# A change to a kernel

A Trainium2 kernel in raw Bass. Each change is traced through the code before it is run; then its result is given, and at the end why.

## The inputs

From the reference program:

~~~python
D_MODEL = 1024
BATCH = 1
SEQ = 512
DEPTH = 2
GRID_W = 64
CTX_LEN = 256
Q_BLOCK = 128
WINDOW = 128
ROPE_BASE = 10000.0
EPS = 1e-6
NEG_INF = -1e30
MLA_HEADS = 8
MLA_NOPE = 64
MLA_ROPE = 32
MLA_V = 64
MLA_Q_RANK = 256
MLA_KV_RANK = 256
GQA_HEADS = 8
GQA_KV_HEADS = 2
GQA_DIM = 64
WIN_HEADS = 8
WIN_KV_HEADS = 2
WIN_DIM = 64
CONV_CH = 512
CONV_K = 3
AB_MIX = MLA_HEADS * MLA_V + GQA_HEADS * GQA_DIM
AB_SPLIT = (MLA_Q_RANK, MLA_KV_RANK, MLA_ROPE,
            GQA_HEADS * GQA_DIM, GQA_KV_HEADS * GQA_DIM, GQA_KV_HEADS * GQA_DIM,
            AB_MIX)
AB_IN = sum(AB_SPLIT)
CD_MIX = WIN_HEADS * WIN_DIM + CONV_CH
CD_SPLIT = (WIN_HEADS * WIN_DIM, WIN_KV_HEADS * WIN_DIM, WIN_KV_HEADS * WIN_DIM,
            CONV_CH, CONV_CH, CONV_CH, CD_MIX)
CD_IN = sum(CD_SPLIT)
PLE_DIM = 256
HEAD_DIM = 128
MIX_WIDTH = D_MODEL
N_HEADS_A = MIX_WIDTH // (2 * HEAD_DIM)
A_QK_DIM = HEAD_DIM // 2
A_V_DIM = HEAD_DIM
N_HEADS_B = MIX_WIDTH // (2 * HEAD_DIM)
QBLK = 128
def setup_inputs(seed=0):
    out = dict(first_inputs(seed))
    for name, value in second_inputs(seed + 1).items():
        if name != "x":
            out[name + "_2"] = value
    return out
def setup_inputs(seed=0):
    import zlib
    import numpy as np
    out = dict(_drawn_inputs(seed))
    spreads = {}
    factors = {'mla_cq_gain': 8.0,
     'mla_ckv_gain': 3.149,
     'mla_q_gain': 8.0,
     'mla_k_gain': 8.0,
     'gqa_q_gain': 8.0,
     'gqa_k_gain': 8.0,
     'win_q_gain': 8.0,
     'win_k_gain': 8.0,
     'win_sink': 8.0,
     'norm_g_2': 5.91,
     'b_forget_2': 8.0,
     'qn_a_2': 8.0,
     'kn_a_2': 8.0,
     'qn_b_2': 8.0,
     'kn_b_2': 8.0,
     'lam_q1_2': 8.0,
     'lam_k1_2': 8.0,
     'lam_q2_2': 2.894,
     'subln_g_2': 8.0,
     'qn_c_2': 8.0,
     'kn_c_2': 8.0}
    for name, (base, spread) in spreads.items():
        noise = np.random.default_rng([zlib.crc32(name.encode()), seed]).standard_normal(out[name].shape)
        drawn = base * np.exp(spread * noise) if base else spread * noise
        out[name] = jnp.asarray(drawn.astype(out[name].dtype))
    for name, factor in factors.items():
        out[name] = (out[name] * factor).astype(out[name].dtype)
    return out
~~~

## The kernel

This version passes the check below. Parts that the changes do not touch are left out, as marked.

~~~python
import math
from contextlib import ExitStack
import numpy as np
import concourse.bass as bass
from concourse import mybir
F32 = mybir.dt.float32
F32R = mybir.dt.float32r
I32 = mybir.dt.int32
ACT = mybir.ActivationFunctionType
ALU = mybir.AluOpType
AX = mybir.AxisListType
P = 128
D = 1024
KT = D // P
NX, NC = 4, 2
# ... lines 16 to 19 left out
CW = 512
# ... lines 21 to 46 left out
        both = np.stack([np.cos(ang.astype(np.float64)), np.sin(ang.astype(np.float64))])
        both = both.reshape(2, NX, P, 2, half).transpose(2, 0, 1, 3, 4)
# ... lines 49 to 58 left out
    def chunk(self, name, w, tiles, lhs, evac, split=True, form="row", kts=KT, slabs=2):
# ... lines 60 to 68 left out
def build(nc, io, out, known):
# ... lines 70 to 76 left out
    def to(name, key, by=1):
        s = sem(name)
        counts[name] += by
        assert (name, key) not in noted, (name, key)
        noted[name, key] = counts[name]
        return s, by
    def at(name, key):
        if known is None:
            return sem(name), 1
        return sem(name), known[name, key]
    with ctx:
        def sb(name, shape, dt=F32):
            return ctx.enter_context(nc.sbuf_tensor(name, shape, dt))
        def same_place(*tensors):
# ... lines 91 to 96 left out
            ctx.enter_context(nc.sbuf_tensor(tensors[0][0][0] + "_place", [P, max(sizes) // 4], F32))
# ... lines 98 to 134 left out
        flog = sb("flog", [P, NX, 4])
        fneg = sb("fneg", [P, NX, 4])
        fexp = sb("fexp", [P, NX, 4])
# ... lines 138 to 143 left out
        hTh, hTl, h2h, buf4, h2l, buf5, cTh, cTl, mla_q = same_place(
# ... lines 145 to 160 left out
        colb, colc = buf6, buf3
        colh = cq[:, :, :].rearrange("p t n -> p (t n)")[:, 0:NX * CW].rearrange("p (c n) -> p c n", c=NX)
        colz = rz[:, 0:NX, CW:D]
        psum = ctx.enter_context(nc.psum_tensor("psum", [P, 8, 512], F32))
# ... lines 165 to 171 left out
        def f32(ap):
            return ap.bitcast(F32)
# ... lines 174 to 237 left out
        def modb_at(name, j):
            if name not in ("gqa", "mla") or j >= len(units_of(name)):
                return None
            n_, r = divmod(j + (len(units_of("gqa")) if name == "mla" else 0), 3)
            return (("product", "turn", None)[r], ST["modb"][n_]) if n_ < len(ST["modb"]) else None
# ... lines 243 to 251 left out
        turn = {
# ... lines 253 to 266 left out
        turns_at = {
            ("in1", 4, 3): [("c", 0, 2)], ("up", 0, 0): [("c", 2, 4)],
            ("out2", 0, 0): [("m2", 2, 4)],
            ("out2", 1, 2): [("h3", 0, 2)], ("out2", 1, 3): [("h3", 2, 4)],
# ... lines 271 to 280 left out
            for u in range(-1 if t_[0] == "h" else 0, 3):
                turns_at[name, 0, u] = [(t_, 2 * u + 2, 2 * u + 4, XT) if t_ == "h2" else (t_, 2 * u + 2, 2 * u + 4)]
        turns_at["in2", 0, 3] = [("h2", 0, 4, CT)]
# ... lines 284 to 291 stand in the diff
                   "ple3": "p3", "in4": "h4", "out4": "m4", "sig4": "g4", "ple4": "p4"}
        bank_of = {}
        for name in turn:
            for k in range(turn[name]["slabs"]):
                n_ = len(turn[name]["groups"])
                early = any(where[2] == -1 and item[0] == name and item[1] <= k < item[2]
                            for where, items in turns_at.items() for item in items)
                for i, g in enumerate(turn[name]["groups"]):
# ... lines 300 to 306 left out
        def units_of(name):
            if name in ("gqa", "mla"):
                return [(h, t) for h in range(8) for t in (0, 4, 1, 5, 2, 3)]
            if name == "diff":
                return [(2 * h + m, t) for h in range(4) for m in range(2) for t in (3, 0, 2, 1)]
            return [(h, t) for h in range(4 if name == "fox" else 8) for t in ((3, 0, 2, 1) if name != "win" else XT)]
        LAG = dict(gqa=1, mla=1, win=1, diff=2, fox=2, odd=2)
# ... lines 314 to 331 left out
        DV = dict(gqa=64, mla=64, win=64, diff=128, fox=128, odd=128)
# ... lines 333 to 371 left out
        def preps_of(name):
            out_, d = [], DK[name]
            qT, kT, _, _ = temps(name)
# ... lines 375 to 381 left out
                    for tiles in ([XT, CT] if wide or name == "win" else [XT]):
# ... lines 383 to 391 left out
        def prep_times(name):
            at_, preps = {}, preps_of(name)
            nxt = 0
            for p_ in preps:
                need = p_[1]
                if need == 0:
                    at_.setdefault(-1, []).append(p_)
                    continue
                heads = [h for h, _ in units_of(name)]
                h = heads[need]
                g = GROUP[name] if p_[0][0] == "k" else 1
                first = next(j for j, a in enumerate(heads) if a // g == h // g - 1) if True else 0
                when = max(nxt, first)
                when = min(when, need - 1)
# ... lines 406 to 411 stand in the diff
        def cols_of(name, t):
            return len(blocks_of(name, t)) * P
        def heads_view(ap, h):
# ... lines 415 to 497 left out
        def _(eng):
# ... lines 499 to 585 left out
            for t in XT:
                for j in range(2):
                    eng.wait_ge(*at(*summed("ple4", t, j)))
                eng.dma_start(out[0, t * P:(t + 1) * P, :], rx[:, t, :]).then_inc(*to("stored", t, 16))
            eng.wait_ge(*at("stored", XT[-1]))
        @block.tensor
        def _(eng):
            reader = {}
            def bank_free(b):
                if b in reader:
                    eng.wait_ge(*at(*reader[b]))
            def turn_group(name, k, g):
# ... lines 598 to 603 left out
                mm.then_inc(*to("turned", (name, k, g[0])))
                reader[b] = ("turn_lo", (name, k, g[0]))
            def product(c, operand_ready, groups_beside):
                hi, lo, slab0 = lhs_of[c["lhs"]]
                w = c["width"]
                for i, u in enumerate(c["units"]):
# ... lines 610 to 612 left out
                    groups, n_tiles = groups_beside(i), len(c["tiles"])
                    for n_, t in enumerate(c["tiles"]):
# ... lines 615 to 618 left out
                        for k in range(2):
                            slab = slab0 + u["k0"] + k
                            first, last_ = i == 0 and k == 0, end and k == 1
                            if c["form"] == "row":
                                a = (hi[:, slab, t * P:(t + 1) * P], lo[:, slab, t * P:(t + 1) * P])
                                ww = (whi[:, s, k, 0:w], wlo[:, s, k, 0:w])
                                dst = psum[:, b, 0:w]
                            else:
                                a = (whi[:, s, k, t * P:(t + 1) * P], wlo[:, s, k, t * P:(t + 1) * P])
                                ww = (hi[:, slab, 0:CW], lo[:, slab, 0:CW])
                                dst = psum[:, b, :]
                            eng.matmul(dst, a[0], ww[0], start=first, stop=False)
                            eng.matmul(dst, a[0], ww[1], start=False, stop=False)
                            mm = eng.matmul(dst, a[1], ww[0], start=False, stop=last_)
                        if end:
                            reader[b] = evac_of(c["name"], t)
                            mm.then_inc(*to("product", (c["name"], t)))
                        elif n_ == n_tiles - 1:
                            mm.then_inc(*to("product", ("unit", u["id"])))
                        for group in groups[n_:n_ + 1] if n_ < n_tiles - 1 else groups[n_:]:
                            turn_group(*group)
# ... lines 640 to 645 stand in the diff
                                continue
                            known_slabs.add((k, g[0]))
                            eng.wait_ge(*at("turn_lo", (operand[name], k, g[0])))
                def groups_at(ci, i):
                    return [(item[0], k, g) for item in turns_at.get((name, ci, i), []) for k, g in groups_of(*item)]
# ... lines 651 to 658 stand in the diff
                s = u["id"] % RAW
                eng.wait_ge(*at(f"load_w{s}", u["id"]))
                if n_ == 0:
                    bank_free(b)
                w_ = raw_of(u)
                for k in range(u["slabs"]):
                    mm = eng.matmul(psum[0:2, b, 0:c["width"]], silu_c[:, u["k0"] + k:16:8], w_[:, k, :],
                                    start=n_ == k == 0, stop=u["k0"] + k == KT - 1)
                mm.then_inc(*to("unit_used", u["id"]))
                reader[b] = ("mod_rows", c["name"])
            def turn_modulation(c):
                b = c["bank"]
                eng.wait_ge(*at("mod_rows", c["name"]))
                bank_free(b)
                for f in range(c["width"] // P):
                    mm = eng.transpose(psum[:, b, 2 * f:2 * f + 2], gate[0:2, c["row"], f * P:(f + 1) * P], ident[0:2, 0:2])
                mm.then_inc(*to("mod_turned", c["name"]))
                reader[b] = evac_of(c["name"], 0)
            def spread_gates(i, streams):
                eng.wait_ge(*at("evac_dve", (last_of_mod[i]["name"], 0)))
                for s in streams:
                    for j in range(2):
# ... lines 681 to 685 left out
                        mm.then_inc(*to("spread", (i, s, j)))
                        reader[b] = ("spread_copied", (i, s, j))
            def running_sums():
                eng.wait_ge(*at("vector", ("flog",)))
                eng.wait_ge(*at("load_tri", 0))
                bank_free(7)
                for t in XT:
                    for b in range(t + 1):
                        mm = eng.matmul(psum[:, 7, t * 4:t * 4 + 4], tri if b == t else ones, fneg[:, b, :],
                                        start=b == 0, stop=b == t)
                mm.then_inc(*to("cumsum", 0))
                reader[7] = ("vector", ("fcum",))
            def attention(name, ready):
                qT, kT, pr, prT = temps(name)
                units, preps = units_of(name), prep_times(name)
                dk, dv = DK[name], DV[name]
                n_units = len(units)
                def prep(p_):
                    key, _, rows, tiles, _, d = p_
                    b = prep_bank(name, p_)
                    bank_free(b)
# ... lines 707 to 713 stand in the diff
                    prep(p_)
                waited = set()
                lag = LAG[name]
                for j in range(n_units + lag + 1):
                    if j < n_units:
                        h, t = units[j]
# ... lines 720 to 726 stand in the diff
                        ks = kT[0:dk, (h // GROUP[name]) % 2, :]
                        if name in ("gqa", "mla"):
                            spans = [(0, 512, 0), (512, 768, 0)] if t < NX else [(512, 768, 512)]
                            spans = [(a, b, a - o) for a, b, o in spans]
                        elif name == "win":
                            lo_, hi_ = max(t - 1, 0), min(t + 2, NX)
# ... lines 733 to 737 left out
                        for a, b, c0 in spans:
                            dst = psum_flat[:, s0 * 512 + c0:s0 * 512 + c0 + b - a]
                            mm = eng.matmul(dst, q_, ks[:, a:b], start=True, stop=name != "fox")
                            if name == "fox":
                                mm = eng.matmul(dst, fq[:, h % 2, t * P:(t + 1) * P], fk[:, h % 2, a:b], start=False, stop=True)
                        mm.then_inc(*to("scores", (name, j)))
                        reader[s0] = ("exps", (name, j))
# ... lines 745 to 751 stand in the diff
                    if lag <= j < n_units + lag:
                        i = j - lag
                        nb = len(blocks_of(name, units[i][1]))
                        eng.wait_ge(*at("exps", (name, i)))
                        for b0, bk in ((0, 4), (4, 5)):
                            if b0 >= nb:
                                continue
                            bank_free(bk)
                            for b in range(b0, min(b0 + 4, nb)):
                                mm = eng.transpose(psum[:, bk, (b - b0) * P:(b - b0 + 1) * P], pr[:, i % 2, b * P:(b + 1) * P], ident[:, :])
                            mm.then_inc(*to("probs_turned", (name, i, b0)))
                            reader[bk] = ("probs_a" if b0 == 0 else "probs_b", (name, i))
                    if lag < j:
                        i = j - lag - 1
# ... lines 766 to 774 left out
                        mm.then_inc(*to("product_v", (name, i)))
# ... lines 776 to 783 left out
            eng.transpose(psum[:, 7, 0:16], silu_tmp[:, :], ident[0:16, 0:16]).then_inc(*to("c_turned", 0))
# ... lines 785 to 814 left out
        def _(eng):
# ... lines 816 to 846 left out
            def evacuate(c, t, n_):
                b, w, kind = c["bank"] + n_, c["width"], c["evac"][1]
                eng.wait_ge(*at("product", (c["name"], t)))
                src, scale = psum[:, b, 0:w], 1.0
                if c["name"][:3] in ("in3", "in4"):
                    scale = row_rstd[:, t:t + 1]
                    eng.wait_ge(*at("vector", ("row_rstd", c["name"][2])))
                if kind in ("mkv0", "mkv1"):
                    h0 = 4 * (kind == "mkv1")
                    both = src.rearrange("p (h d) -> p h d", h=4)
                    eng.activation(mla_k[:, t, :].rearrange("p (h d) -> p h d", h=8)[:, h0:h0 + 4, 0:64], both[:, :, 0:64], ACT.Copy)\
                       .then_inc(*to("mla_keys", (t, h0)))
                    eng.activation(cq[:, t, h0 * 64:(h0 + 4) * 64].rearrange("p (h d) -> p h d", h=4), both[:, :, 64:128], ACT.Copy)\
                       .then_inc(*to("evac_act", (c["name"], t)))
                    return
                parts = pieces(kind, t)
                for n2, (a, b2, dst, fn) in enumerate(parts):
                    key = (c["name"], t) if n2 == len(parts) - 1 else (c["name"], t, n2)
                    eng.activation(dst, src[:, a:b2], fn, scale=scale).then_inc(*to("evac_act", key))
# ... lines 866 to 868 left out
            def turn_hi(name, k0, k1, tiles=None):
                tr = turn[name]
                hi, _, s0 = tr["dst"]
                for k, g in groups_of(name, k0, k1, tiles):
                    b = bank_of[name, k, g[0]]
                    if "affine" in tr:
                        eng.wait_ge(*at("turn_affine", (name, k, g[0])))
                    else:
                        eng.wait_ge(*at("turned", (name, k, g[0])))
                    scale = gain_c[:, tr["gain"], k:k + 1] if "gain" in tr else 1.0
                    eng.activation(hi[:, s0 + k, g[0] * P:(g[-1] + 1) * P], psum[:, b, 0:len(g) * P], ACT.Copy, scale=scale)\
                       .then_inc(*to("turn_hi", (name, k, g[0])))
            def products(*names, beside=None):
                done = ahead_of(names[0])
# ... lines 883 to 885 left out
                        for m, t in enumerate(c["tiles"]):
# ... lines 887 to 890 left out
                for m, (name, i, n_, u) in enumerate(flat):
# ... lines 892 to 899 left out
                    if beside is not None:
# ... lines 901 to 903 left out
            def square_rows(tag, tiles, halves=(0, 1)):
                for j in halves:
                    for t in tiles:
                        for w_ in rows_ready[tag](t, j):
                            eng.wait_ge(*at(*w_))
                        eng.activation(rz[:, t, j * CW:(j + 1) * CW], rx[:, t, j * CW:(j + 1) * CW], ACT.Square,
                                       accum_out=row_ssq[:, j, t:t + 1]).then_inc(*to("row_squares", (tag, j, t)))
            def attention(name):
                qT, kT, pr, prT = temps(name)
                units, preps = units_of(name), prep_times(name)
                def prep(p_):
# ... lines 915 to 928 stand in the diff
                        eng.wait_ge(*at("nmax", (name, j)))
                        if j >= 2:
                            last_half = ("probs_turned", (name, j - 2, 4 if len(blocks_of(name, units[j - 2][1])) > 4 else 0))
                            eng.wait_ge(*at(*last_half))
                        eng.activation(pr[:, j % 2, 0:w], psum_flat[:, s0 * 512:s0 * 512 + w], ACT.Exp,
                                       bias=nmax[:, j % 4:j % 4 + 1], scale=-1.0,
                                       accum_out=rsum[:, j % 4:j % 4 + 1]).then_inc(*to("exps", (name, j)))
                        if name == "win":
                            eng.activation(esink[:, j % 4:j % 4 + 1], sink[:, h:h + 1], ACT.Exp,
                                           bias=nmax[:, j % 4:j % 4 + 1]).then_inc(*to("exp_sink", j))
                    if j >= lag:
                        i = j - lag
                        nb = len(blocks_of(name, units[i][1]))
                        if nb > 4:
                            eng.wait_ge(*at("probs_turned", (name, i, 4)))
                            if i >= 2:
                                eng.wait_ge(*at("product_v", (name, i - 2)))
                            eng.activation(prT[:, i % 2, 512:nb * P], psum[:, 5, 0:(nb - 4) * P], ACT.Copy)\
                               .then_inc(*to("probs_b", (name, i)))
# ... lines 948 to 953 stand in the diff
                    eng.wait_ge(*at("mod_turned", order_of_mod[n_ - 2]["name"]))
                eng.wait_ge(*at("unit_used", c["units"][-1]["id"]))
                eng.activation(gate[0:2, c["row"], 0:c["width"]], psum[0:2, c["bank"], 0:c["width"]], ACT.Copy)\
                   .then_inc(*to("mod_rows", c["name"]))
            def spread(i, streams):
                for s_ in streams:
                    for j in range(2):
                        eng.wait_ge(*at("spread", (i, s_, j)))
                        eng.activation(gate[:, s_, j * CW:(j + 1) * CW], psum[:, 2 * s_ + j, :], ACT.Copy)\
                           .then_inc(*to("spread_copied", (i, s_, j)))
            eng.wait_ge(*at("load_c", 4))
            eng.activation(silu_tmp[:, :], cvec[:, :], ACT.Silu).then_inc(*to("silu_c", 0))
            eng.wait_ge(*at("c_turned", 0))
            eng.activation(silu_c[:, :], psum[:, 7, 0:16], ACT.Copy).then_inc(*to("c_copied", 0))
# ... lines 968 to 971 left out
            def tables(where):
# ... lines 973 to 975 left out
                eng.activation(sin2[:, :, :], turns[:, :, :], ACT.Sin).then_inc(*to("sin", 0))
                eng.activation(cos2[:, :, :], ang[:, :, :], ACT.Sin).then_inc(*to("sin", 1))
                eng.wait_ge(*at("vector", ("lam2", 1)))
                eng.activation(lame[:, :], lam2[:, :], ACT.Exp).then_inc(*to("lam_exp", 0))
# ... lines 980 to 986 left out
            square_rows("2", ALL, (1,))
            split_hi(ahead_of("in2")[1])
            spread(1, (0,))
# ... lines 990 to 998 stand in the diff
            eng.activation(fexp[:, :, :], fexp[:, :, :], ACT.Exp, scale=-1.0).then_inc(*to("f_exp", 0))
            eng.wait_ge(*at("f_exp", 0))
            eng.activation(fexp[:, :, :], fexp[:, :, :], ACT.Ln, bias=1.0).then_inc(*to("f_exp", 1))
            attention("diff")
# ... lines 1003 to 1008 left out
        def _(eng):
            last = [None]
            def note(name, key):
                last[0] = (name, key)
                return to(name, key)
            def after_last():
                if last[0] is not None:
                    eng.wait_ge(*at(*last[0]))
            step = [0]
            def small():
                step[0] += 1
                return note("vector", ("step", step[0]))
            def first_guess(y, x):
                eng.tensor_scalar(y.bitcast(I32), x.bitcast(I32), -0.5, float(0x5F3759DF), ALU.mult, ALU.add).then_inc(*small())
            def refine(y, x, n_, name=None):
# ... lines 1024 to 1029 left out
                eng.scalar_tensor_tensor(out=y, in0=t_, scalar=1.5, in1=y, op0=ALU.add, op1=ALU.mult)\
                   .then_inc(*(note("vector", name) if name else small()))
# ... lines 1032 to 1036 left out
            def norm_stats(name, tiles):
                view, h, d, _, _, _ = norms[name]
                for i, t in enumerate(tiles):
# ... lines 1040 to 1045 left out
                    eng.tensor_reduce(ssq[:, i * h:(i + 1) * h], sq, AX.X, ALU.add).then_inc(*small())
                after_last()
                x = ssq[:, 0:len(tiles) * h]
                eng.tensor_scalar(x, x, 1.0 / d, EPS, ALU.mult, ALU.add).then_inc(*small())
                inverse_root(rstd[:, 0:len(tiles) * h], x, len(tiles) * h)
            def norm_scale(name, t, i):
                view, h, d, g, _, _ = norms[name]
# ... lines 1053 to 1060 left out
            def norm_rope(name, t):
                view, h, d, _, _, kind = norms[name]
# ... lines 1063 to 1065 left out
                _, _, nb, hf = x1.shape
# ... lines 1067 to 1098 left out
            def turn_lo(name, k0, k1, tiles=None):
                tr = turn[name]
                hi, lo, s0 = tr["dst"]
                todo = groups_of(name, k0, k1, tiles)
                def affine(k, g):
                    b = bank_of[name, k, g[0]]
                    eng.wait_ge(*at("turned", (name, k, g[0])))
                    sc, sh = tr["affine"](k, g[0])
                    part = psum[:, b, 0:len(g) * P]
                    eng.tensor_scalar(part, part, sc, sh, ALU.mult, ALU.add).then_inc(*note("turn_affine", (name, k, g[0])))
                if "affine" in tr:
                    after_last()
                    affine(*todo[0])
                for n_, (k, g) in enumerate(todo):
                    b = bank_of[name, k, g[0]]
                    if "affine" in tr and n_ + 1 < len(todo):
                        affine(*todo[n_ + 1])
                    cols = slice(g[0] * P, (g[-1] + 1) * P)
                    eng.wait_ge(*at("turn_hi", (name, k, g[0])))
                    out_, x, h_ = lo[:, s0 + k, cols], psum[:, b, 0:len(g) * P], f32(hi[:, s0 + k, cols])
                    if "gain" in tr:
                        eng.scalar_tensor_tensor(out=out_, in0=x, scalar=gain_c[:, tr["gain"], k:k + 1], in1=h_,
                                                 op0=ALU.mult, op1=ALU.subtract).then_inc(*note("turn_lo", (name, k, g[0])))
                    else:
                        eng.tensor_tensor(out_, x, h_, ALU.subtract).then_inc(*note("turn_lo", (name, k, g[0])))
            def evacuate(c, t, n_):
                b, w, kind = c["bank"] + n_, c["width"], c["evac"][1]
                if kind == "mod":
                    i, f0, nf = c["layer"], c["tile"], w // P
                    eng.wait_ge(*at("mod_turned", c["name"]))
                    src = psum[:, b, 0:2 * nf].rearrange("p (f s) -> p f s", f=nf)
                    bias = mod_b[:, i, f0:f0 + nf].unsqueeze(2).broadcast_to([P, nf, 2])
                    eng.tensor_tensor(modc[:, i, f0:f0 + nf, :], src, bias, ALU.add).then_inc(*note("evac_dve", (c["name"], t)))
                    return
                eng.wait_ge(*at("product", (c["name"], t)))
                src = psum[:, b, 0:w]
                c0 = CW * int(kind[-1])
                r, m = rx[:, t, c0:c0 + w], rz[:, t, c0:c0 + w]
                if kind[:3] == "res":
                    i = int(c["name"][3]) - 1
                    eng.wait_ge(*at("spread_copied", (i, 1 - i, 1)))
                    eng.tensor_tensor(m, src, gate[:, int(t in CT), c0:c0 + w], ALU.mult).then_inc(*note("evac_dve", (c["name"], t)))
                elif kind[:3] == "add":
                    eng.tensor_tensor(r, src, r, ALU.add).then_inc(*note("evac_dve", (c["name"], t)))
                else:
                    eng.wait_ge(*at("evac_act", ("sig" + c["name"][3] + str(int(kind[-1])), t)))
                    eng.tensor_tensor(m, src, m, ALU.mult).then_inc(*note("evac_dve", (c["name"], t)))
                if kind[:3] in ("res", "ple") and t % 2:
                    stage_name = c["name"][:-1]
                    if stage_name == "out1":
                        eng.wait_ge(*at("load_x", 4))
                    after_last()
                    eng.tensor_tensor(r, r, m, ALU.add).then_inc(*note("summed_v", (stage_name, t, int(kind[-1]))))
            def products(name, ci=None):
                for i, c in enumerate(ST[name]):
                    if ci is not None and i != ci:
                        continue
                    for u in range(-1, len(c["units"])):
                        for tr in turns_at.get((name, i, u), []):
                            turn_lo(*tr)
# ... lines 1159 to 1164 stand in the diff
                eng.wait_ge(*at("cumsum", 0))
                after_last()
                cum = psum[:, 7, 0:16].rearrange("p (t h) -> p t h", t=NX)
                eng.tensor_scalar(fcum[:, :, :, 0], cum, -1.0, None, ALU.mult).then_inc(*small())
                eng.tensor_copy(fcum[:, :, :, 3], cum).then_inc(*note("vector", ("fcum",)))
            def attention(name, beside=lambda j: None):
# ... lines 1171 to 1177 stand in the diff
                        sc = psum_flat[:, s0 * 512:s0 * 512 + w]
                        m = nmax[:, j % 4:j % 4 + 1]
                        eng.wait_ge(*at("scores", (name, j)))
                        after_last()
                        bias = bias_of(name, t)
                        label = small() if name == "win" else None
                        if bias is None:
                            eng.tensor_reduce(m, sc, AX.X, ALU.min).then_inc(*(label or note("nmax", (name, j))))
                        else:
                            eng.tensor_tensor_reduce(sc, sc, bias, 1.0, 3.0e38, ALU.add, ALU.min, m).then_inc(*(label or note("nmax", (name, j))))
# ... lines 1188 to 1200 stand in the diff
                        eng.wait_ge(*at("probs_turned", (name, i, 0)))
                        if i >= 2:
                            eng.wait_ge(*at("product_v", (name, i - 2)))
                        eng.tensor_copy(prT[:, i % 2, 0:nb * P], psum[:, 4, 0:nb * P]).then_inc(*note("probs_a", (name, i)))
                    if lag < j:
                        i = j - lag - 1
                        h, t = units[i]
                        rs, ri = rsum[:, i % 4:i % 4 + 1], rinv[:, i % 4:i % 4 + 1]
                        if name == "win":
                            eng.wait_ge(*at("exp_sink", i))
                            eng.tensor_tensor(rs, rs, esink[:, i % 4:i % 4 + 1], ALU.add).then_inc(*small())
                            after_last()
                        else:
                            eng.wait_ge(*at("exps", (name, i)))
                        eng.reciprocal(ri, rs).then_inc(*small())
                        after_last()
                        if name == "diff" and h % 2:
# ... lines 1218 to 1221 left out
                        if name == "diff":
                            dst = buf6[:, t, (h // 2) * P:(h // 2 + 1) * P]
                            if h % 2 == 0:
                                eng.tensor_scalar(dst, o, ri, None, ALU.mult).then_inc(*note("mixed", (name, i)))
                            else:
                                eng.scalar_tensor_tensor(out=dst, in0=o, scalar=ri, in1=dst, op0=ALU.mult, op1=ALU.add)\
                                   .then_inc(*note("mixed", (name, i)))
                        else:
                            c0 = {"gqa": 512 + h * 64, "mla": h * 64, "win": h * 64, "fox": 512 + h * P, "odd": h * P}[name]
                            dst = rz[:, t, c0:c0 + DV[name]]
                            eng.scalar_tensor_tensor(out=dst, in0=o, scalar=ri, in1=dst, op0=ALU.mult, op1=ALU.mult)\
                               .then_inc(*note("mixed", (name, i)))
                    beside(j)
            eng.wait_ge(*at("load_c", 4))
            for i in range(2):
                eng.tensor_scalar(mod_b[:, i, 8:16], mod_b[:, i, 8:16], 1.0, None, ALU.add).then_inc(*small())
# ... lines 1238 to 1247 left out
            eng.tensor_scalar(turns[:, :, :], ang[:, :, :], 1.0 / (2 * math.pi), MAGIC, ALU.mult, ALU.add).then_inc(*small())
            after_last()
            eng.tensor_scalar(turns[:, :, :], turns[:, :, :], MAGIC, None, ALU.subtract).then_inc(*small())
            for part in TWO_PI_PARTS:
                after_last()
                eng.scalar_tensor_tensor(out=ang[:, :, :], in0=turns[:, :, :], scalar=-part, in1=ang[:, :, :],
                                         op0=ALU.mult, op1=ALU.add).then_inc(*small())
# ... lines 1255 to 1258 left out
            eng.tensor_scalar(ang[:, :, :], ang[:, :, :], math.pi / 2, None, ALU.add).then_inc(*small())
# ... lines 1260 to 1262 left out
            eng.tensor_tensor(ang[:, :, :], ang[:, :, :], cos2[:, :, :], ALU.add).then_inc(*small())
            after_last()
            eng.tensor_scalar(ang[:, :, :], ang[:, :, :], lim, -lim, ALU.min, ALU.max).then_inc(*note("vector", ("cos_arg",)))
            for i in range(2):
                after_last()
                eng.tensor_tensor_reduce(squares[:, 0:64], lamv[:, 2 * i, :], lamv[:, 2 * i + 1, :], 1.0, 0.0, ALU.mult, ALU.add,
                                         lam2[:, i:i + 1]).then_inc(*note("vector", ("lam2", i)))
# ... lines 1270 to 1279 left out
            eng.tensor_tensor(nlam[:, :], lame[:, 1:2], lame[:, 0:1], ALU.subtract).then_inc(*small())
            after_last()
            eng.tensor_scalar(nlam[:, :], nlam[:, :], -LAM_INIT, None, ALU.add).then_inc(*small())
            def mla_norms(j):
                n_, t = ("mq", "mk")[j // 15 % 2], j % 15
                if j < 30 and t < NT:
                    _, h, d, _, _, _ = norms[n_]
                    eng.wait_ge(*at("squares_g", (n_, t)))
                    after_last()
                    eng.tensor_reduce(ssq[:, t * h:(t + 1) * h], squares[:, 0:h * d].rearrange("p (h d) -> p h d", h=h), AX.X, ALU.add)\
                       .then_inc(*note("vector", ("reduced", n_, t)))
# ... lines 1291 to 1293 left out
            def root_steps(n_, r):
                n_heads = len(norms[n_][4]) * norms[n_][1]
                x, y = ssq[:, 0:n_heads], root_of[n_]
                after_last()
                if r == 0:
                    eng.tensor_scalar(x, x, 1.0 / norms[n_][2], EPS, ALU.mult, ALU.add).then_inc(*small())
                elif r == 1:
                    first_guess(y, x)
                else:
                    refine(y, x, n_heads, ("root", n_) if r == 4 else None)
# ... lines 1304 to 1307 left out
            scaled_rows("2")
            products("in2", 0)
            products("in2", 1)
# ... lines 1311 to 1316 stand in the diff
                if r == 0:
                    for n_ in ("in22", "in23", "in24", "in26"):
                        eng.wait_ge(*at("evac_act", (n_, c)))
# ... lines 1320 to 1323 left out
                elif r == 1:
                    eng.tensor_scalar(y, u, conv_w[:, 1, c:c + 1], None, ALU.mult).then_inc(*small())
                elif r == 2:
                    eng.scalar_tensor_tensor(out=y[:, 1:CW], in0=u[:, 0:CW - 1], scalar=conv_w[:, 0, c:c + 1], in1=y[:, 1:CW],
                                             op0=ALU.mult, op1=ALU.add).then_inc(*small())
                elif r == 3:
                    eng.scalar_tensor_tensor(out=y[:, 0:CW - 1], in0=u[:, 1:CW], scalar=conv_w[:, 2, c:c + 1], in1=y[:, 0:CW - 1],
                                             op0=ALU.mult, op1=ALU.add).then_inc(*small())
                elif r == 4:
                    eng.tensor_tensor(y, y, colb[:, c, :], ALU.mult).then_inc(*small())
# ... lines 1334 to 1342 stand in the diff
            for n_ in ("qa", "ka", "qb", "kb"):
                norm(n_)
            for t in XT:
                eng.wait_ge(*at(*evac_of("in36", t)))
            after_last()
            bf = gain("b_forget_2").unsqueeze(1).broadcast_to([P, NX, 4])
            eng.tensor_tensor(flog[:, :, :], flog[:, :, :], bf, ALU.add).then_inc(*small())
            after_last()
# ... lines 1351 to 1360 stand in the diff
                    eng.wait_ge(*at("squares_g", ("sub", j)))
# ... lines 1362 to 1369 stand in the diff
            products("ple3")
            products("in4", 0)
            row_stats("4", XT)
# ... lines 1373 to 1382 left out
        def _(eng):
            def split_lo(u):
                w, s = u["chunk"]["width"], u["split"] % SPL
                eng.wait_ge(*at("split_hi", u["id"]))
                eng.tensor_tensor(wlo[:, s, :, 0:w], wraw[:, u["id"] % RAW, :, 0:w], f32(whi[:, s, :, 0:w]), ALU.subtract)\
                   .then_inc(*to("split_lo", u["id"]))
# ... lines 1389 to 1392 left out
            def note(name, key):
                last[0] = (name, key)
                return to(name, key)
            def after_last():
                if last[0] is not None:
                    eng.wait_ge(*at(*last[0]))
            step = [0]
            def small():
                step[0] += 1
                return note("gpsimd", ("step", step[0]))
            def mla_norms():
                for name in ("mq", "mk"):
                    view, h, d, _, _, _ = norms[name]
                    for t in ALL:
# ... lines 1407 to 1414 left out
                        eng.tensor_tensor(sq, view(t), view(t), ALU.mult).then_inc(*note("squares_g", (name, t)))
                for name, roots in (("mq", rstd), ("mk", mk_rstd)):
                    view, h, d, g, _, kind = norms[name]
# ... lines 1418 to 1429 left out
            def sub_norms():
                view, h, d, g, _, _ = norms["sub"]
# ... lines 1432 to 1448 left out
            def rope(name, t):
                view, h, _, _, _, kind = norms[name]
                x1, x2, c_, s_ = rope_parts(kind, view(t), t)
                _, _, nb, hf = x1.shape
# ... lines 1453 to 1466 left out
                for t in c["tiles"][::2]:
# ... lines 1468 to 1472 left out
            def products(*names, then=()):
                flat = [(name, i, u) for name in names for i, c in enumerate(ST[name]) for u in c["units"]]
                done, sums = ahead_of(names[0]), []
# ... lines 1476 to 1518 left out
    for _ in range(2):
# ... lines 1520 to 1527 left out
~~~

## The check

Each version is built for the chip and then run in the instruction-level simulator with its race detector on. The run must end, and the outputs must be finite and agree with the reference within bounds. A version can fail by a data race, a semaphore race, a deadlock, NaN or inf, wrong values, a read of memory that it has not written, or a refusal by the build. The simulator fills memory that was never written with NaN and refuses most reads of bytes that still belong to an earlier tile. The race detector takes semaphore waits and drains, with what follows from them, as order. Queue order serves between TensorE's matmuls and transposes, except in the row-tile case below; on another engine it does not order a compute instruction's write after an earlier compute instruction's read, whatever the distance. It also counts as data races, when nothing orders them, two engines on one PSUM bank and 32-partition quadrant, reads included; two matmuls from different row tiles of one tiling mode into one bank and quadrant; and two Pool instructions in which different Q7 cores both read or both write the same 16 partitions, the cores being counted from each operand's start partition. A wait on an engine's compute instruction covers its earlier compute instructions. Most reads of SBUF or PSUM bytes last written under another tensor's name are refused, padding included.

## Change 1, to the kernel above

~~~diff
--- before.py
+++ after.py
@@ -284,8 +284,11 @@
         turns_at["in2", 1, 0], turns_at["in2", 1, 1] = [("h2", 4, 6, CT)], [("h2", 6, 8, CT)]
         late_turns = {"mla": "m1", "win": "m2", "fox": "m3", "odd": "m4"}
         def late_turn(name, j):
-            k = j - (len(units_of(name)) - 3)
-            return (late_turns[name], k) if name in late_turns and k in (0, 1) else None
+            if name not in late_turns:
+                return None
+            groups = groups_of(late_turns[name], 0, 2)
+            n_ = j - (len(units_of(name)) - 1 - len(groups))
+            return (late_turns[name], groups[n_][0], groups[n_][0] + 1, groups[n_][1]) if 0 <= n_ < len(groups) else None
         def groups_of(name, k0, k1, tiles=None):
             return [(k, g) for k in range(k0, k1) for g in turn[name]["groups"] if tiles is None or g == tiles]
         operand = {"in1": "h1", "up": "c", "out1": "m1", "in2": "h2", "out2": "m2", "in3": "h3", "out3": "m3", "sig3": "g3",
@@ -406,6 +409,8 @@
                 at_.setdefault(when, []).append(p_)
                 nxt = when + 1
             return at_
+        def copied(name, p_):
+            return ("heads_copied_v" if p_[0] in [q_[0] for q_ in prep_times(name)[-1]] else "heads_copied", (name, p_[0]))
         def prep_bank(name, p_):
             first = [q_[0] for q_ in prep_times(name)[-1]]
             return (7, 5, 4)[first.index(p_[0]) % 3] if p_[0] in first else 7
@@ -640,6 +645,9 @@
             def products(name):
                 known_slabs = set()
                 def operand_ready(slab, tiles):
+                    if name == "out2" and slab == 4 and slab not in known_slabs:
+                        known_slabs.add(slab)
+                        eng.wait_ge(*at("conv", ("lo", 3)))
                     for k in (slab, slab + 1):
                         for g in turn[operand[name]]["groups"]:
                             if (k, g[0]) in known_slabs or (name == "out2" and k >= 4) or not set(g) & set(tiles):
@@ -651,8 +659,6 @@
                 for ci, c in enumerate(ST[name]):
                     for group in groups_at(ci, -1):
                         turn_group(*group)
-                    if name == "out2" and ci == 0:
-                        eng.wait_ge(*at("conv", ("lo", 3)))
                     product(c, operand_ready, lambda i, ci=ci: groups_at(ci, i))
             def modulation_unit(c, n_):
                 b, u = c["bank"], c["units"][n_]
@@ -707,7 +713,7 @@
                     for n_, t in enumerate(tiles):
                         mm = eng.transpose(psum[0:d, b, n_ * P:(n_ + 1) * P], rows(t), ident[:, :])
                     mm.then_inc(*to("heads_turned", (name, key)))
-                    reader[b] = ("heads_copied", (name, key))
+                    reader[b] = copied(name, p_)
                 for w_ in ready:
                     eng.wait_ge(*at(*w_))
                 for p_ in preps.get(-1, []):
@@ -720,7 +726,7 @@
                         for p_ in preps_of(name):
                             if p_[1] <= j and p_[0] not in waited:
                                 waited.add(p_[0])
-                                eng.wait_ge(*at("heads_copied", (name, p_[0])))
+                                eng.wait_ge(*at(*copied(name, p_)))
                         s0 = score_bank(name, j)
                         bank_free(s0)
                         q_ = qT[0:dk, h % 2, t * P:(t + 1) * P]
@@ -745,7 +751,7 @@
                     for p_ in preps.get(j, []):
                         prep(p_)
                     if late_turn(name, j) is not None:
-                        for k, g in groups_of(late_turn(name, j)[0], late_turn(name, j)[1], late_turn(name, j)[1] + 1):
+                        for k, g in groups_of(*late_turn(name, j)):
                             turn_group(late_turn(name, j)[0], k, g)
                     if name == "diff" and j == 8:
                         running_sums()
@@ -915,14 +921,12 @@
                     key, _, _, tiles, dst, d = p_
                     eng.wait_ge(*at("heads_turned", (name, key)))
                     eng.activation(dst, psum[0:d, prep_bank(name, p_), 0:len(tiles) * P], ACT.Copy).then_inc(*to("heads_copied", (name, key)))
-                for p_ in preps.get(-1, []):
-                    prep(p_)
                 lag = LAG[name]
                 for j in range(len(units) + lag):
                     for p_ in preps.get(j, []):
                         prep(p_)
                     if late_turn(name, j) is not None:
-                        turn_hi(late_turn(name, j)[0], late_turn(name, j)[1], late_turn(name, j)[1] + 1)
+                        turn_hi(*late_turn(name, j))
                     if j < len(units):
                         h, t = units[j]
                         w, s0 = cols_of(name, t), score_bank(name, j)
@@ -948,6 +952,10 @@
                     beside = modb_at(name, j)
                     if beside is not None and beside[0] == "product":
                         mod_rows(beside[1])
+                    c, r = divmod(j - 1, 6)
+                    if name == "win" and r == 5 and 0 <= c < NX:
+                        eng.wait_ge(*at("conv", ("done", c)))
+                        eng.activation(hTh[:, 4 + c, 0:CW], colb[:, c, :], ACT.Copy).then_inc(*to("conv_hi", c))
             def mod_rows(c):
                 n_ = order_of_mod.index(c)
                 if n_ >= 2:
@@ -990,9 +998,6 @@
             products("in2")
             ahead("out2")
             attention("win")
-            for c in range(4):
-                eng.wait_ge(*at("conv", ("done", c)))
-                eng.activation(hTh[:, 4 + c, 0:CW], colb[:, c, :], ACT.Copy).then_inc(*to("conv_hi", c))
             products("out2", "in3", beside=lambda where: square_rows("3", XT) if where == ("in3", 0, 3) else None)
             ahead("out3")
             eng.wait_ge(*at("vector", ("fabs",)))
@@ -1159,6 +1164,11 @@
                     if c["evac"][0] == "dve":
                         for m, t in enumerate(c["tiles"]):
                             evacuate(c, t, m)
+            def log_gates():
+                eng.wait_ge(*at("f_exp", 1))
+                eng.tensor_scalar(fneg[:, :, :], flog[:, :, :], 0.0, None, ALU.min).then_inc(*small())
+                after_last()
+                eng.tensor_tensor(fneg[:, :, :], fneg[:, :, :], fexp[:, :, :], ALU.subtract).then_inc(*note("vector", ("flog",)))
             def running_sums():
                 after_last()
                 eng.memset(fcum[:, :, :, :], 1.0).then_inc(*small())
@@ -1171,7 +1181,14 @@
                 qT, kT, pr, prT = temps(name)
                 units = units_of(name)
                 lag = LAG[name]
+                for p_ in prep_times(name)[-1]:
+                    key, _, _, tiles, dst, d = p_
+                    eng.wait_ge(*at("heads_turned", (name, key)))
+                    eng.tensor_copy(dst, psum[0:d, prep_bank(name, p_), 0:len(tiles) * P]).then_inc(*note("heads_copied_v", (name, key)))
                 for j in range(len(units) + lag + 1):
+                    step_ = modb_at(name, j - 1) if j > 0 else None
+                    if step_ is not None and step_[0] == "turn":
+                        evacuate(step_[1], 0, 0)
                     if j < len(units):
                         h, t = units[j]
                         w, s0 = cols_of(name, t), score_bank(name, j)
@@ -1188,13 +1205,10 @@
                         if name == "win":
                             after_last()
                             eng.tensor_tensor(m, m, nsink[:, h:h + 1], ALU.min).then_inc(*note("nmax", (name, j)))
-                    step_ = modb_at(name, j - 1) if j > 0 else None
-                    if step_ is not None and step_[0] == "turn":
-                        evacuate(step_[1], 0, 0)
                     if late_turn(name, j) is not None:
-                        turn_lo(late_turn(name, j)[0], late_turn(name, j)[1], late_turn(name, j)[1] + 1)
-                    if name == "diff" and j == 9:
-                        running_sums()
+                        turn_lo(*late_turn(name, j))
+                    if name == "diff" and j in (5, 9):
+                        (log_gates if j == 5 else running_sums)()
                     if lag <= j < len(units) + lag:
                         i = j - lag
                         nb = min(4, len(blocks_of(name, units[i][1])))
@@ -1311,6 +1325,11 @@
             for n_ in ("wk", "wq"):
                 norm(n_)
             def conv(j):
+                if j % 6 == 2 and j // 6 in range(1, NX + 1):
+                    c = j // 6 - 1
+                    eng.wait_ge(*at("conv_hi", c))
+                    eng.tensor_tensor(hTl[:, 4 + c, 0:CW], colb[:, c, :], f32(hTh[:, 4 + c, 0:CW]), ALU.subtract)\
+                       .then_inc(*note("conv", ("lo", c)))
                 c, r = divmod(j, 6)
                 if c >= NX:
                     return
@@ -1334,9 +1353,6 @@
                 else:
                     eng.tensor_tensor(colb[:, c, :], y, colz[:, c, :], ALU.mult).then_inc(*note("conv", ("done", c)))
             attention("win", conv)
-            for c in range(4):
-                eng.wait_ge(*at("conv_hi", c))
-                eng.tensor_tensor(hTl[:, 4 + c, 0:CW], colb[:, c, :], f32(hTh[:, 4 + c, 0:CW]), ALU.subtract).then_inc(*note("conv", ("lo", c)))
             products("out2")
             products("in3", 0)
             row_stats("3", XT)
@@ -1351,10 +1367,6 @@
             eng.tensor_scalar(fneg[:, :, :], flog[:, :, :], -1.0, None, ALU.mult).then_inc(*small())
             after_last()
             eng.tensor_tensor(fexp[:, :, :], flog[:, :, :], fneg[:, :, :], ALU.max).then_inc(*note("vector", ("fabs",)))
-            eng.wait_ge(*at("f_exp", 1))
-            eng.tensor_scalar(fneg[:, :, :], flog[:, :, :], 0.0, None, ALU.min).then_inc(*small())
-            after_last()
-            eng.tensor_tensor(fneg[:, :, :], fneg[:, :, :], fexp[:, :, :], ALU.subtract).then_inc(*note("vector", ("flog",)))
             attention("diff")
             def subln(j):
                 if j < NX:
@@ -1362,8 +1374,9 @@
                     after_last()
                     eng.tensor_reduce(ssq[:, 4 * j:4 * j + 4], squares[:, 0:CW].rearrange("p (h d) -> p h d", h=4), AX.X, ALU.add)\
                        .then_inc(*note("vector", ("reduced", "sub", j)))
-                elif j < NX + 5:
-                    root_steps("sub", j - NX)
+                elif j == NX:
+                    for r in range(5):
+                        root_steps("sub", r)
             attention("fox", subln)
             products("out3")
             products("sig3")
~~~

### Trace

1. The hunks in order.
   - `late_turn` now yields one (slab, group) per trip.
   - `copied` is new and picks semaphore `heads_copied_v` for the first preps.
   - PE `operand_ready` takes over the wait on `("conv", ("lo", 3))`, at slab 4 of out2.
   - PE `reader[b]` and the score wait use `copied`.
   - PE and ACT pass the whole late-turn tuple.
   - ACT drops the first preps and gains `conv_hi` inside win, writing `hTh[:, 4+c]`.
   - The ACT conv loop after win goes.
   - DVE gets `log_gates` (fneg, fexp, flog) and the first head copies (banks 7, 5, 4).
   - The `evacuate` of a modulation moves ahead of the score reduce.
   - `log_gates` runs at diff j=5, and conv lo moves inside `conv(j)`.
   - The DVE conv lo loop and the old gate lines go, and `subln` runs five root steps at j=4.

2. Late turn. For fox (16 units), with one group per slab, there are 2 groups, so n_ = j-13 and the trips are 13 and 14, the same as the old `j - (16 - 3)`. For mla (48 units), with two groups per slab, there are 4, at j = 43, 44, 45, 46. Could a source row be unfinished at 43? Slabs 0 and 1 hold columns 0 to 255, which is mla heads 0 to 3, units 0 to 23; `mixed` for these comes far earlier. The three engines call the same function, and `groups_of(name, k, k+1, g)` filters by `g == tiles`, so each key is noted once. If consecutive groups share a bank, PE at 44 waits for `turn_lo` of trip 43. DVE reaches that after `scores` 43 and `turn_hi` 43, both earlier. On ACT, `turn_hi` stands before `nmax` is waited for. No cycle appears.

3. Does the earlier write at mla 43 to 46 hit rows still to be turned? mla_q is in the same `same_place` call as hTh. Head 7 starts at unit 42. Its preps have `when = min(when, need - 1)`, at most 41, so those transposes precede on PE, and the late-turn writes wait on a later PE instruction. Closed for preps.

4. First copies move from ACT to DVE. PE transposes into bank 7, 5 or 4 and posts `heads_turned`; DVE waits for it, copies, and posts `heads_copied_v`. The order of the DVE loop is `prep_times(name)[-1]`, the same list as PE's. A fourth prep reuses bank 7, and `bank_free` waits on `copied`, which DVE posts at its first copy, so there is no bank conflict and no cycle. The separate semaphore name leaves `heads_copied` to ACT alone, so no wait can be met by two engines' increments.
   - Is the destination still read by the former attention? Those readers are PE matmuls issued before the transposes, and the wait on the transpose covers them.
   - Former ACT writes of qT and kT were awaited by PE before its scores, so that order also reaches DVE.
   - Does a later ACT prep overwrite slot `h % 2` out of order? PE awaited every need-0 copy before scores 0, since `p_[1] <= 0` holds for them, and ACT's own prep waits for a later transpose. Closed.
   - A VectorE copy from PSUM to SBUF is legal; the Trainium skill's PSUM page lets VectorE read any dtype there.

5. Can DVE blocking at the head of attention stop PE? PE needs `ready` and free banks 7, 5 and 4. Bank 4 is freed by `probs_a` and bank 5 by `probs_b` of the former attention; the DVE loop there runs to `len + lag + 1`, so its copies are behind it. For mla the Pool norms need the DVE reductions and roots, which run beside gqa. For diff the DVE norms stand ahead. The entries of `ready` are left out. The printed lines give no wait for later DVE work.

6. ACT without the first preps. Its first `pr` write in an attention waits on `nmax` 0, behind PE scores 0, hence behind the former transposes of `pr`. Ordered.

7. Convolution timing in win (32 units, lag 1). DVE conv steps run at j = 0 to 23, and `done` comes at j = 5, 11, 17, 23. ACT's test `divmod(j - 1, 6)` with r == 5 fires at j = 6, 12, 18, 24, within its 33 trips. The DVE lo test gives j = 8, 14, 20, 26 and c = 0, 1, 2, 3, within 34 trips. At DVE trip 8 the wait is for ACT's trip 6, which needs only `nmax` 6 and `done` 0. No cycle.

8. Neighbours of lo on DVE. At j=8, lo(0) is followed by step r=2 of c=1, which reads y from r=1 at j=7. Is that read ordered? The reduce of trip 8 begins with `after_last()`, whose last was the r=1 step, so it is. Lo writes only hTl, and its colb input is covered by `conv_hi`, which follows `done`. The next `after_last` names lo and stands ahead of the r=2 step. At j=26, c=4 returns after lo. The keys ("lo", 0..3) are each noted once.

9. Who still uses hTh and hTl slabs 4 to 7 while win runs? The place is shared with h2h, buf4, h2l and buf5. The in2 matmuls on h2 precede win on PE, and `heads_turned` orders ACT after them. Do buf4 or buf5 hold win rows under slabs 4 to 7? The offsets and the win views are left out, so this cannot be settled from print. Late turns already wrote slabs 0 and 1 of the place within win. This is the one open point.

10. out2. `operand_ready` compares an integer 4 with a set otherwise holding tuples, which is harmless. The same argument serves as the turn key k, so it is the unit's slab; with two slabs a unit the values are 0, 2, 4, 6. At 4 the wait for lo(3) covers lo(0) to lo(2) and, through DVE's own waits, all of `conv_hi`; slab 6 follows in order.

11. Modulation evacuation. PE's modulation steps are in left-out lines, but `modb_at(name, j - 1)` refers to PE's prior trip. DVE at the top of trip j waits for `mod_turned` of PE trip j-1, which rests on `nmax` j-1 or older and `probs_a` of DVE trips up to j-1. It no longer stands behind scores j; the wait for scores j and `nmax` j now stand behind it, and `mod_turned` of PE trip j-1 rests on neither. The following `after_last` covers it.

12. Gates. DVE posts `fabs`; ACT runs Exp and Ln and posts `f_exp` 1 before its diff attention; DVE waits at j=5. The first fneg write follows the `fabs` read of fneg through ACT's wait chain. `flog` is posted at j=5, PE's `running_sums` waits for it at j=8, and DVE waits for `cumsum` at j=9: acyclic. The `after_last` between the two fneg operations moves with them and separates them.

13. `subln` at j=4 calls `root_steps` five times, each opening with `after_last()`, and step 4 still posts `("root", "sub")`. Pool simply gets it sooner.

14. Weighing: no printed line gives a certain fault. The riskiest new access is ACT's `conv_hi` write into `hTh[:, 4+c]` during win. Its source is closed by the `done` wait and its consumer by the slab 4 wait; the aliasing of buf4 and buf5 remains unseen. A remaining `heads_copied` wait in an unseen line would be another hazard, but nothing printed shows one. The forecast is a pass, with moderate confidence.

Verdict before the run: it passes the check (chance of passing: 73 in 100).

### Result

The version failed with a data race.

~~~text
PsumBankConflict: PSUM bank conflict (core 0): PE WRITE(psum) and the earlier Activation READ(psum) both use PSUM bank 3, partitions 0-31, and nothing orders them: the earlier instruction is Activation instruction #505 and engine PE is only synchronized with Activation instructions through #504.
Prior Instruction I-12012 : ACT Activation wait:S[product]>=138 out=[dt.float32@rz_set+3584:[[6144, 128], [1, 512]]] in=[dt.float32@psum_set+1536:[[4096, 128], [1, 512]], 0, 1, 0] func=ActivationFunctionType.Silu  update:S[evac_act]++1
Current Instruction I-5510 :  PE Matmult out=[dt.float32@psum_set+1536:[[4096, 128], [1, 128]]] in=[dt.float32@kT1_set+256:[[1536, 64], [1, 128]], dt.float32@qT1_set+128:[[1536, 64], [1, 128]]] start_tensor_calc=True stop_tensor_calc=True tile_size=(64, 128) tile_position=(0, 0)  update:S[scores]++1
~~~

## Trying a fix

PE's current instruction, a 64-row score matmul, writes 128 columns at psum element 1536, the start of bank 3. The earlier ACT instruction #505 is a Silu reading bank 3 into rz element 3584 = 3*1024 + 512, hence tile 3; PE is synchronized through #504 only. Key offset 256 and query offset 128 fit win unit 1: five blocks, 640 columns, likely score bank 2 spilling into bank 3. `bank_free(s0)` protects only the first bank. Formerly PE waited on ACT's `heads_copied`, which followed these evacuations; moving the first copies to DVE, with `eng.wait_ge(*at(*copied(name, p_)))`, removed that cover. Scores wider than 512 need the write to each of both banks ordered after that bank's last reader; freeing both and recording both as read by `exps` does that. Doing so at the score write also covers gqa and mla, 768 columns wide, and keeps the copies on DVE.

~~~diff
--- before.py
+++ after.py
@@ -730,4 +730,6 @@
                         s0 = score_bank(name, j)
                         bank_free(s0)
+                        if cols_of(name, t) > 512:
+                            bank_free(s0 + 1)
                         q_ = qT[0:dk, h % 2, t * P:(t + 1) * P]
                         ks = kT[0:dk, (h // GROUP[name]) % 2, :]
@@ -749,4 +751,6 @@
                         mm.then_inc(*to("scores", (name, j)))
                         reader[s0] = ("exps", (name, j))
+                        if cols_of(name, t) > 512:
+                            reader[s0 + 1] = ("exps", (name, j))
                     for p_ in preps.get(j, []):
                         prep(p_)
~~~

Before unit 1 of win, PE now waits for the recorded reader of bank 3, the Silu evacuation, which ACT finishes before its attention loop. The later record names an `exps` that needs only scores already issued, so no wait cycle should arise. Semaphore totals stay unchanged. The main risk is a second fault hidden by this early stop: the convolution's writes into hTh and hTl during win rest on aliases that are left out. Chance of passing: 73 in 100.

The patched version passed the check.

The run confirms that the wait on the second bank closes the race, and shows no second fault; the patched version was not run on a chip. The patch cures the fault and keeps the change. Neither hunk was tested alone. "768 columns wide" holds for gqa and mla only at `t < NX`; other tiles score 256. An `exps` also needs `nmax` and, from unit 2, `probs_turned`, so "needs only scores" is false. That the score bank is 2 is a guess at left-out lines.

## Why change 1 failed

PE's write to each PSUM bank of a score tile must be ordered after that bank's last reader, by a wait on that reader or by another wait that covers it. The check counts two engines on one bank and quadrant as a race, and the Trainium skill's PSUM page says that a TensorE write and a ScalarE read there collide with a hardware error and wrong data. A run on a chip could give that error and wrong values whenever the two overlap.

Before the change, the second bank had no wait of its own. PE's wait on ACT's `heads_copied` protected it, because a wait on an engine's compute instruction covers its earlier compute instructions; the wait on DVE's `heads_copied_v` did not cover the Silu.

The trace in hindsight. Step 4 quoted the swap to `heads_copied_v` and closed it by asking about banks 7, 5, 4 and the copy destinations; its "no bank conflict" holds for those prep banks alone. It did not ask what else PE's former wait on ACT had ordered.

Step 5 reasoned about "the former attention" and its `probs_a` and `probs_b`; before win stands `products("in2")`, whose evacuations also leave readers on banks. No step set `bank_free(s0)` beside `dst = psum_flat[:, s0 * 512 + c0:...]`, where c0 can reach 512. Together with the printed `lo_, hi_` line and `reader[s0] = ("exps", (name, j))`, that would have shown the unguarded second bank. Step 6 ordered only `pr`. Step 7's "needs only `nmax` 6 and `done` 0" is false, since ACT's trip 6 also waits on `probs_turned` and `product_v` of earlier units; this had no part in the fault.

Step 9's open aliasing question was not the fault: the patched version keeps those lines and passed the check. Step 9 was wrong to call it the one open point, and step 14 to rank the `conv_hi` write as the riskiest new access.

To carry over. When a copy moves from one engine to another under a new semaphore, list every earlier instruction of the old engine that the consumer's wait also covered, and check that the write to each bank of a multi-bank tile is still ordered after that bank's last reader, directly or through another wait.
